# A change to a kernel

A Trainium2 kernel in Tile. Each change is traced through the code before it is run; then its result is given, and at the end why.

## The inputs

From the reference program:

~~~python
D_MODEL = 1024
BATCH = 1
SEQ = 1024
DEPTH = 1
DEC_BATCH = 8
DEC_SEQ = 8
PAST_LEN = 4096
PAGE_SIZE = 128
N_HEADS = 8
N_KV_HEADS = 2
HEAD_DIM = 64
GQA_GROUP = N_HEADS // N_KV_HEADS
IDX_HEADS = 8
IDX_DIM = 64
TOPK_MAX = 256
Q_BLOCK = 128
GLA_HEADS = 4
GLA_DK_TOT = D_MODEL // 2
GLA_DV_TOT = D_MODEL
GLA_DK = GLA_DK_TOT // GLA_HEADS
GLA_DV = GLA_DV_TOT // GLA_HEADS
GATE_RANK = 16
GATE_TAU = 16.0
GLA_CHUNK = 64
D_FF = 4 * D_MODEL
NORM_EPS = 1e-5
DN_ALPHA = (2 * DEPTH) ** 0.25
DN_BETA = (8 * DEPTH) ** -0.25
PROJ_SPLITS = (
    ('q_a', N_HEADS * HEAD_DIM),
    ('k_a', N_KV_HEADS * HEAD_DIM),
    ('v_a', N_KV_HEADS * HEAD_DIM),
    ('q_i', IDX_HEADS * IDX_DIM),
    ('k_i', IDX_DIM),
    ('w_i', IDX_HEADS),
    ('q_b', GLA_DK_TOT),
    ('k_b', GLA_DK_TOT),
    ('v_b', GLA_DV_TOT),
    ('g_b', GLA_DV_TOT),
    ('a_b', GATE_RANK),
    ('gate_a', D_MODEL),
    ('gate_b', D_MODEL),
)
kernel_name = 'dsa_gla_gated_hybrid_step'
def setup_inputs(seed: int = 0) -> dict:
    key = jax.random.key(seed)
    ks = jax.random.split(key, 24)
    f32 = jnp.float32
    n_pages = PAST_LEN // PAGE_SIZE
    used = DEC_BATCH * n_pages
    n_pool = used + max(1, used // 4)
    def nrm(k, shape, scale):
        return jax.random.normal(k, shape, f32) * scale
    page_table = jax.random.permutation(ks[0], n_pool)[:used].reshape(DEC_BATCH, n_pages).astype(jnp.int32)
    return {
        'x_prompt': nrm(ks[1], (BATCH, SEQ, D_MODEL), 1.0),
        'x_sample': nrm(ks[2], (DEC_BATCH, DEC_SEQ, D_MODEL), 1.0),
        'cache_k': nrm(ks[3], (DEPTH, n_pool, PAGE_SIZE, N_KV_HEADS, HEAD_DIM), 1.0),
        'cache_v': nrm(ks[4], (DEPTH, n_pool, PAGE_SIZE, N_KV_HEADS, HEAD_DIM), 1.0),
        'cache_kidx': nrm(ks[5], (DEPTH, n_pool, PAGE_SIZE, IDX_DIM), 1.0),
        'state_gla': nrm(ks[6], (DEPTH, DEC_BATCH, GLA_HEADS, GLA_DK, GLA_DV), 0.5),
        'page_table': page_table,
        'w_in': nrm(ks[7], (DEPTH, D_MODEL, D_IN), D_MODEL ** -0.5),
        'w_alpha2': nrm(ks[8], (DEPTH, GATE_RANK, GLA_DK_TOT), GATE_RANK ** -0.5),
        'b_alpha': nrm(ks[9], (DEPTH, GLA_DK_TOT), 0.1),
        'gla_norm_g': 1.0 + nrm(ks[10], (DEPTH, GLA_DV), 0.02),
        'w_attn_o': nrm(ks[11], (DEPTH, N_HEADS * HEAD_DIM, D_MODEL), (N_HEADS * HEAD_DIM) ** -0.5),
        'w_gla_o': nrm(ks[12], (DEPTH, GLA_DV_TOT, D_MODEL), GLA_DV_TOT ** -0.5),
        'w_out': nrm(ks[13], (DEPTH, D_MODEL, D_MODEL), DN_BETA * D_MODEL ** -0.5),
        'ln1_g': 1.0 + nrm(ks[14], (DEPTH, D_MODEL), 0.02),
        'ln1_b': nrm(ks[15], (DEPTH, D_MODEL), 0.02),
        'w_ff1': nrm(ks[16], (DEPTH, D_MODEL, D_FF), D_MODEL ** -0.5),
        'w_ff2': nrm(ks[17], (DEPTH, D_FF, D_MODEL), DN_BETA * D_FF ** -0.5),
        'ln2_g': 1.0 + nrm(ks[18], (DEPTH, D_MODEL), 0.02),
        'ln2_b': nrm(ks[19], (DEPTH, D_MODEL), 0.02),
    }
def setup_inputs(seed=0):
    import zlib
    import numpy as np
    out = dict(_drawn_inputs(seed))
    spreads = {}
    factors = {'gla_norm_g': 25.03,
     'ln1_g': 2.757,
     'ln1_b': 2.762,
     'ln2_g': 8.436,
     'ln2_b': 8.232,
     'cache_k': 3.815,
     'cache_v': 2.992,
     'cache_kidx': 3.147}
    for name, (base, spread) in spreads.items():
        noise = np.random.default_rng([zlib.crc32(name.encode()), seed]).standard_normal(out[name].shape)
        drawn = base * np.exp(spread * noise) if base else spread * noise
        out[name] = __import__('jax').numpy.asarray(drawn.astype(out[name].dtype))
    for name, factor in factors.items():
        out[name] = (out[name] * factor).astype(out[name].dtype)
    return out
~~~

## The kernel

This version passes the check below. Parts that the changes do not touch are left out, as marked.

~~~python
from collections import deque
from contextlib import ExitStack
import numpy as np
import concourse.bacc as bacc
import concourse.bass as bass
import concourse.tile as tile
from concourse import bass_utils, mybir
from concourse._compat import with_exitstack
from concourse.masks import make_identity
F32 = mybir.dt.float32
F32R = mybir.dt.float32r
BF = mybir.dt.bfloat16
# ... lines 13 to 15 left out
OP = mybir.AluOpType
# ... lines 17 to 19 left out
P = 128
TP = 1024
TS = 64
T = TP + TS
# ... lines 24 to 31 left out
CH = ((0, 384), (384, 384), (768, 320))
# ... lines 33 to 35 left out
NPG = 34
QIS = 4
NPX = 8
NBP = 32
NBS = 6
NRW = 6
NBW = 5
NCW = 8
KFIRST = 6
NSM = 6
NSH = 6
KAHEAD = 2
NGA = 2
IAHEAD = 3
IFROM = 7
LATE_I = 1.5
VAHEAD = 1
SCRATCH = 4096
OBLEAD = 1
OBFLY = 3
NAHL = 4
OBLATE = -9.0
GAHEAD = 2
BLEAD = 1
DEEP = 2
TS_SLACK = 3.0
# ... lines 62 to 70 left out
M_GL = 0.0
# ... lines 72 to 77 left out
WLATE = 4.0
def f32(ap):
    return ap.bitcast(F32)
# ... lines 81 to 84 left out
class Clock:
    def __init__(self, uses):
        self.uses, self.left, self.seen, self.key = uses, {}, {}, {}
        self.free, self.owed, self.short = {}, {}, []
        self.t = dict.fromkeys(("pe", "dve", "act", "pool", "sp"), 0.0)
        self.ring = {}
        self.fly = deque(maxlen=8)
        self.written = {}
        self.used = {}
        self.after = {}
# ... lines 95 to 98 left out
        self.pinned = set()
    def take(self, tile, name, tag, bufs):
        k = (name, self.seen.get((name, None), 0))
        self.seen[name, None] = k[1] + 1
        n = tile.tensor.name
        self.key[n] = k
        self.seen[k] = 0
        if self.uses:
            free = self.free.setdefault(tag, [0.0] * bufs)
            self.left[n] = (self.uses.get(k, 0), tag)
            if free:
                t = min(free)
                free.remove(t)
            else:
                t = self.t["pe"] + 3.0
                self.owed[tag] = self.owed.get(tag, 0) + 1
                self.short.append((tag, name))
            self.after[n] = t
        return tile
# ... lines 118 to 143 left out
    def bank(self, tile):
        name = tile.tensor.name
        self.psum.add(name)
        free = [i for i in range(8) if self.banks[i] is None or self.banks[i] not in self.pinned]
        i = min(free, key=lambda i: self.used.get(self.banks[i], 0.0))
        self.after[name] = self.used.get(self.banks[i], 0.0)
        self.banks[i] = name
# ... lines 151 to 158 left out
            return 0.069 + n * {"reciprocal": 0.00625, "tensor_tensor_scan": 0.0021}.get(op, 0.00104) + 0.06 * (aps > 3)
# ... lines 160 to 179 left out
        outs = [k[n] for n in ("out", "accum_out") if isinstance(k.get(n), bass.AP)]
# ... lines 181 to 190 left out
        held = e in self.shared and self.locks(e, op, outs, ins)
# ... lines 192 to 222 left out
        self.clock, self.raw, self.name = clock, raw, name
# ... lines 224 to 231 left out
    def __init__(self, clock, gen, engines=("dve", "act"), slack=2.0, margin=None):
        self.clock, self.gen, self.engines, self.slack = clock, gen, engines, slack
        self.margin = MARGIN if margin is None else margin
        self.need, self.cond, self.done = (), None, False
# ... lines 236 to 253 left out
        self.clock = clock
        self.streams = []
    def add(self, gen, engines=("dve", "act"), slack=2.0, margin=None, at=None):
        s = Stream(self.clock, gen, engines, slack, margin)
        self.streams.insert(len(self.streams) if at is None else at, s)
        return s
    def run(self, until):
        c = self.clock
        while not all(s.done for s in list(until)):
# ... lines 263 to 280 left out
def hybrid_step(ctx, tc, A, O, uses):
    nc = tc.nc
    clock = Clock(uses)
    eng = [Engine(clock, r, n) for r, n in ((nc.tensor, "pe"), (nc.vector, "dve"), (nc.scalar, "act"), (nc.gpsimd, "pool"), (nc.sync, "sp"))]
    pe, dve, act, pool, sp = eng
    psum = ctx.enter_context(tc.tile_pool(name="psum", bufs=8, space=PSUM))
    dram = ctx.enter_context(tc.tile_pool(name="dram", bufs=1, space=DRAM))
    consts = ctx.enter_context(tc.tile_pool(name="consts", bufs=1))
    both = ctx.enter_context(tc.tile_pool(name="both", bufs=1))
# ... lines 290 to 293 left out
    ob_s = [dram.tile([P, T], F32, name=f"ob_s{f}") for f in range(8)]
# ... lines 295 to 297 left out
    def bank(name, pin=False):
        t = psum.tile([P, 512], F32, name=name, tag="bank", bufs=8)
        clock.bank(t)
        if pin:
            clock.pinned.add(t.tensor.name)
        return t
    def unpin(t):
        clock.pinned.discard(t.tensor.name)
    def const(name, shape, dt=F32):
        return consts.tile(shape, dt, name=name, tag=name, bufs=1)
    def xpage(name, dt=F32, shape=(P, 2, 384)):
        return clock.take(both.tile(list(shape), dt, name=name, tag="px", bufs=NPX), name, "px", NPX)
# ... lines 310 to 321 left out
def front(ph, tc, env, A, O):
    nc = tc.nc
    clock = env["clock"]
    pe, dve, act, pool, sp = env["eng"]
    bank, unpin, const, idf = env["bank"], env["unpin"], env["const"], env["idf"]
    qa_s, ka_s, va_s, ob_s, at_s, ga_s = (env[n] for n in ("qa_s", "ka_s", "va_s", "ob_s", "at_s", "ga_s"))
    pgs = ph.enter_context(tc.tile_pool(name="pgs", bufs=1))
    env["deep"] = 1 << 30
    env["alone"] = ()
    gpool = ph.enter_context(tc.tile_pool(name="csg", bufs=1))
    phase = ph.enter_context(ExitStack())
    cs = [phase.enter_context(tc.tile_pool(name="csa", bufs=1, reuse_waits="tile"))]
    order = Order(clock)
    def page(name, dt=F32, shape=None):
        return clock.take(pgs.tile(shape or [P, T], dt, name=name, tag="pg", bufs=NPG), name, "pg", NPG)
    def small(name, n=512, dt=F32, p=P):
        if n * (1 if dt == I8 else 4) <= 1024:
            return clock.take(pgs.tile([p, n], dt, name=name, tag="sh", bufs=NSH), name, "sh", NSH)
        return clock.take(pgs.tile([p, n], dt, name=name, tag="sm", bufs=NSM), name, "sm", NSM)
    def tiny(name, n=8, dt=F32, p=P):
        return clock.take(pgs.tile([p, n], dt, name=name, tag="ty", bufs=24), name, "ty", 24)
    def cst(name, shape, dt=F32):
        return clock.take(cs[0].tile(shape, dt, name=name, tag=name, bufs=1), name, "cst " + name, 1)
    def csg(name, shape, dt=F32):
        return clock.take(gpool.tile(shape, dt, name=name, tag=name, bufs=1), name, "csg " + name, 1)
    def sub(out, a, b, late=0.0):
        n = out.free_size() if callable(out.free_size) else out.free_size
        if clock.t["pool"] + 0.0021 * n < clock.t["dve"] + 0.00104 * n + late:
# ... lines 350 to 355 stand in the diff
            act.activation(x, x, AF.Copy, scale=r)
        else:
# ... lines 358 to 364 left out
    def w_load(i):
        src, kt, m = jobs[i][0]
        pages = []
        for k0 in range(0, kt, 1024 // m):
            kn = min(1024 // m, kt - k0)
            r = page(f"wr{i}_{k0}", F32, [P, kn, m])
            sp.dma_start(r, src[:, k0:k0 + kn, :])
            pages.append([r, None, kn])
        wt[i] = pages
    def w_split(i):
        for n, e in enumerate(wt[i]):
            r = e[0]
# ... lines 377 to 384 stand in the diff
            while state["dma"] <= min(state["split"] + (1 if i < env["deep"] else 2), len(jobs) - 1):
                w_load(state["dma"])
                state["dma"] += 1
# ... lines 388 to 393 stand in the diff
                ls.append(l[:, k, :])
        return hs, ls
    W1 = A["w1"]
    jobs.append([(W1[4], 8, P), None, None])
    jobs.append([(W1[0], 8, P), None, None])
    w_load(0)
    state["dma"] = 1
# ... lines 401 to 403 left out
    for c, (c0, n) in enumerate(CH):
# ... lines 405 to 449 left out
    for c, (c0, n) in enumerate(CH):
# ... lines 451 to 486 left out
    for _ in range(NGA):
# ... lines 488 to 493 left out
    gn5 = csg("gn5", [P, 2])
# ... lines 495 to 518 left out
        dve.tensor_scalar(gn5, gn5, 0.5, None, op0=OP.mult)
# ... lines 520 to 531 left out
    def fmajor(w, c, name):
        c0, n = CH[c]
        ps = bank(name, True)
        yield from mm3(ps[:, :n], w[0], w[1], [x[:, c0:c0 + n] for x in xh], [x[:, c0:c0 + n] for x in xl])
        unpin(ps)
# ... lines 537 to 542 left out
    wtok = cst("wtok", [P, 8, 8])
    def to_stacks(ps, c, st):
        c0, n = CH[c]
# ... lines 546 to 554 stand in the diff
        def run(w):
# ... lines 556 to 562 stand in the diff
    def misc_job(w):
        for c in range(3):
            c0, n = CH[c]
# ... lines 566 to 576 left out
        sp.dma_start(O["kidxT"], misc[0:64])
        flags.add("misc")
    flags = set()
    def wtok_job():
        yield lambda: "misc" in flags
        yield [misc]
        pw = bank("pw")
        for t in range(8):
            pe.transpose(pw[:, t * 8:(t + 1) * 8], misc[96:104, t * P:(t + 1) * P], idf[96:104, 96:104])
        act.activation(wtok, pw[:, :64].rearrange("p (a b) -> p a b", b=8), AF.Copy, scale=float(np.float32(8.0 ** -0.5)))
    def qa_job(f):
        def run(w):
# ... lines 589 to 595 stand in the diff
    scp = {}
    qz = page("qz", F32R, [P, 4, 2, P])
    def idx_prompt():
        yield lambda: s_wtok.done
        for grp in ((7,), (6,), (5,), (4, 2)):
            pg = page(f"sc{grp[0]}")
            o = 0
            for qt in grp:
                scp[qt] = pg[:, o:o + (qt + 1) * P]
# ... lines 605 to 607 left out
        for h in range(8):
            yield lambda: h in qis
            q = qis.pop(h)
# ... lines 611 to 640 left out
    def idx_sample():
# ... lines 642 to 662 left out
        yield lambda: s_pg.done and "scores" in flags
# ... lines 664 to 668 left out
        yield lambda: s_ip.done
        def chunk(p, kh, kl, n):
            ps = bank("pss")
            pe.matmul(ps[:, :n], qz[:, p, 0, :], kh, start=True, stop=False)
            pe.matmul(ps[:, :n], qz[:, p, 0, :], kl, start=False, stop=False)
            pe.matmul(ps[:, :n], qz[:, p, 1, :], kh, start=False, stop=True)
# ... lines 675 to 684 stand in the diff
        for qq in range(4):
            po = [bank("po0", True), bank("po1", True)]
            pend = None
            for p in range(4):
# ... lines 689 to 694 left out
                kh, kl = raw.pop(n)
                for e in range(2):
                    s = slice(e * 512, e * 512 + 512)
# ... lines 698 to 706 stand in the diff
            for e in range(2):
                o = ss[qq % 2][own, e * 512:(e + 1) * 512]
                act.activation(o, po[e][oth], AF.Copy)
                dve.tensor_tensor(o, o, po[e][own], op=OP.add)
                unpin(po[e])
# ... lines 712 to 717 stand in the diff
        yield [po]
        t1 = small("t1", 64, p=64)
# ... lines 720 to 727 left out
    def ka_job(w):
        st = [page(f"ka{i}", F32R) for i in range(4)]
        for c in range(3):
            c0, n = CH[c]
            s = slice(c0, c0 + n)
# ... lines 733 to 758 left out
        order.add(va_tail(vf.pop(0)), at=0)
    def va_tail(vf):
        yield [vf]
        for i in range(2):
            vp = page(f"vp{i}", F32R, [P, 4, 2, 2, 64])
            pt = bank("pvt")
# ... lines 765 to 772 left out
        pt = bank("pvt")
# ... lines 774 to 776 left out
    mk = {}
    MKP = ((7, 6), (5, 4, 2), (3, 1, 0))
    class Grp:
        def __init__(self, name, tiles, sign=0, cst_=None):
# ... lines 781 to 828 left out
        dve.scalar_tensor_tensor(out, eq[:, :w], -1.0, gt[:, :w], op0=OP.add, op1=OP.add)
        yield ()
    ACT_SEARCH = (6, 5, 3)
    DVE_SEARCH = (7, 4, 2)
    def masks(g, qts, gte):
        for i, grp in enumerate(MKP if not mk else ()):
            msk = page(f"msk{i}", BF, [P, 2 * T])
            o = 0
            for qt in grp:
                mk[qt] = msk[:, o:o + (qt + 1) * P]
                o += (qt + 1) * P
        for j, qt in enumerate(qts):
            yield from fin(scp[qt], g.u[:, j:j + 1].bitcast(F32), mk[qt], gte)
            pool.tensor_scalar(mk[qt], mk[qt], BIG, None, op0=OP.mult)
    def top_first():
        yield lambda: s_ip.done
# ... lines 845 to 916 left out
        ps = pairs(prt[:, 0:2])
# ... lines 918 to 934 left out
        ps = pairs(prt[:, 0:2])
# ... lines 936 to 1026 left out
    def gla(h):
# ... lines 1028 to 1032 left out
        ps = bank("psas")
# ... lines 1034 to 1038 left out
        act.activation(kts[:TS], ps[:TS, P:2 * P], AF.Copy)
        dve.tensor_sub(kts[TS:], ps[:TS, P:2 * P], f32(kts[:TS]))
        vh, vl = small("gvh", 256, F32R), small("gvl", 256, F32R)
# ... lines 1042 to 1047 stand in the diff
        def half(i):
            st[i] = page(f"gst{i}", F32, [P, 4, 256])
            sp.dma_start(st[i], A["state"][4 * i:4 * i + 4, h].rearrange("b k v -> k b v"))
        half(0)
        def sample():
# ... lines 1053 to 1056 left out
            for i in range(2):
                kz = small("gkz", 512, F32R).rearrange("p (a b) -> p a b", b=P)
                pool.tensor_tensor(kz, f32(kts)[:, None, :].to_broadcast([P, 4, P]),
                                   brow[:, 4 * i:4 * i + 4, None].to_broadcast([P, 4, P]), op=OP.mult)
                yield [st[i], qz]
                for b in range(4):
                    pe.matmul(po[:TS, :256], qz[:, 4 * i + b, :], st[i][:, b, :], start=False, stop=i == 1 and b == 3)
# ... lines 1064 to 1085 stand in the diff
                s = slice((4 * i + j) * P, (4 * i + j + 1) * P)
                pe.matmul(ps[:, j * P:(j + 1) * P], k[:, s], q[:, s], start=True, stop=True)
            at = small("gat", 512).rearrange("p (a b) -> p a b", b=P)
            act.activation(at, ps.rearrange("p (a b) -> p a b", b=P), AF.Copy)
            pool.affine_select(at, at, pattern=[[0, 4], [1, P]], compare_op=OP.is_ge, fill=0.0, base=0, channel_multiplier=-1)
            yield ()
            ps = bank("pskt")
            for j in range(4):
                s = slice((4 * i + j) * P, (4 * i + j + 1) * P)
                pe.transpose(ps[:, j * P:(j + 1) * P], k[:, s], idf)
            kt = small("gkt", 512).rearrange("p (a b) -> p a b", b=P)
            act.activation(kt, ps.rearrange("p (a b) -> p a b", b=P), AF.Copy)
            return at, kt
        smp = sample()
        S = Sm = None
        at, kt = yield from quads(0)
        for ci in range(8):
# ... lines 1103 to 1105 left out
            pu = bank("pu")
            pe.matmul(pu[:, :256], kt[:, ci % 4, :], v, start=True, stop=True)
            po = bank("po", True)
            pe.matmul(po[:, :256], at[:, ci % 4, :], v, start=True, stop=ci == 0)
            u = small("u", 256)
            act.activation(u, pu[:, :256], AF.Copy, scale=g["lm"][:, ci:ci + 1])
# ... lines 1112 to 1118 left out
                pe.matmul(po[:, :256], q[:, s], Sm, start=False, stop=True)
            unpin(po)
            if ci == 0:
# ... lines 1122 to 1131 stand in the diff
            act.activation(v, po[:, :256], AF.Copy)
            if ci == 3:
                at, kt = at2, kt2
        yield from smp
        sp.dma_start(O["gla_p"][h], S)
# ... lines 1137 to 1142 left out
        for _ in range(4):
# ... lines 1144 to 1147 left out
        for ci in range(9):
            v = (va, vb)[ci // 4][:, ci % 4, :] if ci < 8 else vs[:TS]
            m = P if ci < 8 else TS
            act.activation(v, v, AF.Copy, scale=y[:m, ci:ci + 1])
# ... lines 1152 to 1157 stand in the diff
            o = g["o"]
            js = slice(j * P, (j + 1) * P)
            for c in range(3):
                c0, n = CH[c]
                pg = yield from fmajor(w, c, f"gb{h}{j}_{c}")
                t = small("gt")
                act.activation(t[:, :n], pg[:, :n], AF.Tanh, scale=0.5)
                po = bank("pot")
                for tt in range(c0 // P, (c0 + n + P - 1) // P):
                    x0 = tt * P - c0
                    if tt < 8:
# ... lines 1169 to 1178 stand in the diff
            for c in range(3):
                c0, n = CH[c]
                ps = yield from fmajor(w, c, f"gate{i}{f}_{c}")
# ... lines 1182 to 1188 left out
    def loadq(i):
        if i < len(units):
            qt, hp = units[i]
            qs[i] = clock.take(cs[0].tile([P, 2, P], F32R, name=f"qq{qt}{hp}", tag="qq", bufs=3), f"qq{qt}{hp}", "qq", 3)
# ... lines 1193 to 1201 left out
    def at_load():
        yield lambda: s_gl.done and s_tp.done and s_tq.done and state["job"] >= mark["start"]
        phase.close()
        cs[0] = ph.enter_context(tc.tile_pool(name="csb", bufs=1, reuse_waits="tile"))
# ... lines 1206 to 1208 left out
    def at_soft():
        yield lambda: ("v", 0) in kv
        def expo(x):
            p, mx, w = x[2], x[3], (x[0][0] + 1) * P
            act.activation(p[:, :w], p[:, :w], AF.Exp, scale=0.125, bias=mx[:, 2:3], accum_out=mx[:, 3:4])
# ... lines 1214 to 1219 stand in the diff
                soft.append((x[0], [d[2] for d in done]))
                done.clear()
        done = []
        fly = deque()
        for i, (qt, hp) in enumerate(units):
            yield lambda: len(soft) < 2
            loadq(i + 2)
            q = qs.pop(i)
# ... lines 1228 to 1235 left out
            for h in range(2):
                p = pair[:, h] if w <= 512 else page("pp", F32, [P, TP])
                mx = tiny("mx", 4)
                for j in range(nk):
# ... lines 1240 to 1245 left out
                    dve.tensor_tensor_reduce(out=p[:, k0:k0 + n], in0=ps[:, :n], in1=mk[qt][:, k0:k0 + n], scale=1.0, scalar=NEG,
# ... lines 1247 to 1250 left out
                fly.append(((qt, hp), h, p, mx))
                if len(fly) > 1:
                    yield [fly[-2][3][:, 2:3]]
# ... lines 1254 to 1266 stand in the diff
            yield [po]
# ... lines 1268 to 1284 stand in the diff
                if tails[0][1] is None:
                    tails.popleft()
        for _ in units:
            yield lambda: len(soft) > 0
            (qt, hp), pd = soft[0]
            vp = kv["v", hp // 2]
            po = bank("pov", True)[:, :256]
            pend = deque()
            def flush(kt, m, hl, last):
                for j in range(m):
                    for e in range(2):
                        pe.matmul(po, vp[:, kt + j], hl[:, e, 256 * j:256 * j + 256],
                                  start=kt + j + e == 0, stop=last and j == m - 1 and e == 1)
            for kt in range(0, qt + 1, 2):
                yield pd
                m = min(2, qt + 1 - kt)
                pt = bank("ppt")[:, :256 * m]
                for j in range(m):
                    for h in range(2):
# ... lines 1304 to 1323 stand in the diff
            yield tails[0][1]
            step()
    qsc = float(np.float32(P ** -0.5))
    jobs[0][1] = misc_job
    def job(src, run, cond=None):
        jobs.append([src, run, cond])
# ... lines 1330 to 1332 left out
    for f in range(1, 4):
        job(wtile(f), qi_job(f), lambda f=f: len(qis) <= QIS)
    job(wtile(5), ka_job)
    job(wtile(6), va_job)
# ... lines 1337 to 1340 left out
        for _ in range(n):
# ... lines 1342 to 1345 left out
    for h in range(4):
        job(wtile(11 + 2 * h), qkb_job(h, "q", qsc))
        job(wtile(12 + 2 * h), qkb_job(h, "k", 1.0))
        job((A["wvb"][h], 8, 256), vb_job(h))
        more_gates(0)
        if h:
            mark["start"] = len(jobs) + 2
            for j in range(2):
                job(wtile(19 + 2 * (h - 1) + j), g_job(h - 1, j), lambda h=h: "o" in G[h - 1])
    more_gates(NGATE)
    for j in range(2):
        job(wtile(25 + j), g_job(3, j), lambda: "o" in G[3])
    more_gates(16)
    ob = []
    late = deque()
    merge_at = len(jobs)
# ... lines 1362 to 1368 stand in the diff
                if j == 0:
                    obr.append(page(f"obl{k}", F32R))
                if len(fly) >= OBFLY:
                    yield [fly.popleft()]
                sp.dma_start(f32(obr[k][:, s]), ob_s[k][:, s])
                fly.append(f32(obr[k][:, s]))
                gone.append((k, s))
    def ob_split():
        for c, (c0, n) in enumerate(CH):
            s = slice(c0, c0 + n)
# ... lines 1379 to 1414 left out
    at = {}
    mix_at = len(jobs)
# ... lines 1417 to 1441 left out
        ps = bank("pma", True)[:, :CH[c][1]]
        r = [at[k, c] for k in range(4)]
        yield from mm3(ps, w[0], w[1], [x[0] for x in r], [x[1] for x in r])
        unpin(ps)
        g, t = gp.pop(i)
        dve.scalar_tensor_tensor(g, g, 1.0, ps, op0=OP.add, op1=OP.mult)
# ... lines 1448 to 1493 left out
    def main():
# ... lines 1495 to 1506 left out
        while late:
            late.popleft()()
    def heads():
        for h in range(4):
            yield from gla(h)
    def decays():
        for h in range(4):
            g = G[h]
            yield lambda: s_la.done and "q" in g and "k" in g and (h < 2 or "o" in G[h - 2])
            yield from gla_pre(h)
            g["pre"] = True
    s_wtok = order.add(wtok_job(), engines=())
    s_va = []
# ... lines 1520 to 1530 stand in the diff
    order.add(ob_load(), engines=(), at=0)
    order.add(ob_split(), slack=1.0, at=2)
    s_pv = order.add(at_pv(), margin=M_PV, at=1)
    s_sf = order.add(at_soft(), margin=M_SF, at=2)
    env.update(ka_n=ka_n, v_n=v_n, ix_k=ix_k, ix_v=ix_v, p_b=p_b, p_q=p_q)
    order.run([s_ip, s_is])
    order.run(list(order.streams))
def back(ph, tc, env, A, O):
    nc = tc.nc
    pe, dve, act, pool, sp = env["eng"]
    clock, bank, unpin, const, lnp = (env[n] for n in ("clock", "bank", "unpin", "const", "lnp"))
    idf = env["idf"]
    order = Order(clock)
    at_s, ga_s = env["at_s"], env["ga_s"]
    ka_n, v_n, ix_k, ix_v, p_b, p_q = (env[n] for n in ("ka_n", "v_n", "ix_k", "ix_v", "p_b", "p_q"))
    pgs = ph.enter_context(tc.tile_pool(name="bpg", bufs=1, reuse_waits="tile"))
    def page(name, dt=F32R):
        return clock.take(pgs.tile([P, 2, 384], dt, name=name, tag="pg", bufs=NBP), name, "bpg", NBP)
    xpage = env["xpage"]
    def wide(name, dt=F32R, shape=(P, 2, 512)):
        return clock.take(pgs.tile(list(shape), dt, name=name, tag="cw", bufs=NCW), name, "bcw", NCW)
    def small(name, dt=F32):
        return clock.take(pgs.tile([P, 384], dt, name=name, tag="sm", bufs=NBS), name, "bsm", NBS)
    def own(name, shape, dt=F32, bufs=1):
        return clock.take(pgs.tile(shape, dt, name=name, tag=name, bufs=bufs), name, "own " + name, bufs)
    def sub(out, a, b):
        n = out.free_size() if callable(out.free_size) else out.free_size
        if clock.t["pool"] + 0.0021 * n < clock.t["dve"] + 0.00104 * n:
            pool.tensor_tensor(out, a, b, op=OP.subtract)
        else:
            dve.tensor_sub(out, a, b)
    for name, shape, bufs in (("cw", [P, 2, 512], NCW), ("pg", [P, 2, 384], NBP), ("sm", [P, 384], NBS), ("bw", [P, 2, 512], NBW)):
        pgs.tile(shape, F32, name=f"first_{name}", tag=name, bufs=bufs)
    on = own("on", [P, P])
# ... lines 1565 to 1567 left out
    class Weights:
# ... lines 1569 to 1571 left out
        def add(self, src, k):
            self.src.append((src, k))
            return len(self.src) - 1
        def load(self):
            i = self.split + len(self.raw)
            src, kt = self.src[i]
# ... lines 1578 to 1602 left out
        def get(self, i, splits=1, raws=4):
            self.ahead(i, splits, raws)
            ts = self.t.pop(i)
            return [t[:, 0, k, :] for t in ts for k in range(4)], [t[:, 1, k, :] for t in ts for k in range(4)]
    def w_tile(name, dt, shape):
        return clock.take(pgs.tile(shape, dt, name=name, tag="bw", bufs=NBW), name, "bbw", NBW)
# ... lines 1609 to 1615 left out
    def mm3(ps, w, r, ks=None):
# ... lines 1617 to 1625 left out
    def ln(c, z, s, gi, emit, tag):
# ... lines 1627 to 1633 left out
        s2 = small("ls2")
        off = sorted({0, P, n - P})
# ... lines 1636 to 1638 left out
        for f in range(9):
            if f < 8:
                dve.tensor_tensor(z[f], z[f], pm[:, :n], op=OP.subtract)
            if q is not None:
                e, x = (pool, s3) if f in (4, 6) else (dve, s2)
                e.tensor_tensor(x[:, :n], x[:, :n], q[:, :n], op=OP.add)
            if f < 8:
                q = small("lq") if f > 1 else None
                act.activation((q if f > 1 else s3 if f else s2)[:, :n], z[f], AF.Square)
            yield ()
        dve.tensor_tensor(s2[:, :n], s2[:, :n], s3[:, :n], op=OP.add)
        yield [s2[:, :n]]
        pv = bank("plv")
        for j, o in enumerate(off):
            pe.matmul(pv[:, j:j + 1], s2[:, o:o + P], on[:, :1], start=True, stop=True)
        yield [pv[:, :3]]
        r3 = clock.take(pgs.tile([P, 4], F32, name="lr", tag="r3", bufs=2), "lr", "r3", 2)
        act.activation(r3[:, :3], pv[:, :3], AF.Sqrt, bias=eps)
        yield [r3[:, :3]]
        dve.reciprocal(r3[:, :3], r3[:, :3])
        yield [r3[:, :3]]
        r = bank("plr", True)
        for j, o in enumerate(off):
            pe.matmul(r[:, o:o + P], r3[:, j:j + 1].to_broadcast([P, P]), idf, start=True, stop=True)
        yield [r[:, :n]]
        run = []
        for f in range(10):
            if f < 8:
                dve.scalar_tensor_tensor(z[f], z[f], lnp[:, gi, f:f + 1], r[:, :n], op0=OP.mult, op1=OP.mult)
                run.append(emit(f, z[f], lnp[:, gi + 1, f:f + 1]))
# ... lines 1669 to 1671 left out
        unpin(r)
        normed.add((tag, c))
    norms = []
    def norm(*a):
        norms.append(order.add(ln(*a), at=sum(not x.done for x in norms)))
    def ln_last(c, z, gi, emit):
        n = CH[c][1]
        off = sorted({0, P, n - P})
# ... lines 1680 to 1686 left out
        pe.matmul(pm[:, :n], on, s, start=True, stop=True)
        m0 = small("lm")[:, :n]
        act.activation(m0, pm[:, :n], AF.Copy, scale=2.0)
        for f in (6, 7):
            x = acc[f // 2, c][:, f % 2, :n]
            pool.tensor_tensor(x, x, m0, op=OP.subtract)
        flags.add("shifted")
        s2, sd = small("ls2")[:, :n], small("lsd")[:, :n]
        pv, pd = bank("plv", True), bank("pld", True)
        for f in range(8):
            yield lambda: len(z) > f
            if f < 6:
                yield [z[f]]
                dve.tensor_tensor(z[f], z[f], m0, op=OP.subtract)
            q = small("lq")[:, :n] if f else s2
            yield [z[f]]
            act.activation(q, z[f], AF.Square)
            if 0 < f < 7:
                pool.tensor_tensor(s2, s2, q, op=OP.add)
            if f == 5:
                dve.tensor_tensor(sd, z[4], z[5], op=OP.add)
            if f == 6:
                pool.tensor_tensor(sd, sd, z[6], op=OP.add)
                yield [s2, sd]
                pe.matmul(pd[:, :n], on, sd, start=True, stop=False)
        yield [q]
        for j, o in enumerate(off):
            for i, (x, y) in enumerate(((s2, q), (sd, z[7]))):
                pe.matmul(pv[:, 3 * i + j:3 * i + j + 1], x[:, o:o + P], on[:, :1], start=True, stop=False)
                pe.matmul(pv[:, 3 * i + j:3 * i + j + 1], y[:, o:o + P], on[:, :1], start=False, stop=True)
        pe.matmul(pd[:, :n], on, z[7], start=False, stop=True)
        unpin(pv)
        unpin(pd)
        yield [pv[:, :6]]
        r3 = clock.take(pgs.tile([P, 4], F32, name="lr", tag="r3", bufs=2), "lr", "r3", 2)
        v3 = clock.take(pgs.tile([P, 4], F32, name="lr", tag="r3", bufs=2), "lr", "r3", 2)
        dve.tensor_copy(v3[:, :3], pv[:, 3:6])
        dve.tensor_tensor(v3[:, :3], v3[:, :3], v3[:, :3], op=OP.mult)
        dve.tensor_tensor(v3[:, :3], pv[:, :3], v3[:, :3], op=OP.subtract)
        act.activation(r3[:, :3], v3[:, :3], AF.Sqrt, bias=eps)
        ds = small("lds")[:, :n]
        act.activation(ds, pd[:, :n], AF.Copy)
        dve.tensor_tensor(z[0], z[0], pd[:, :n], op=OP.subtract)
        dve.reciprocal(r3[:, :3], r3[:, :3])
        for f in (5, 6, 7):
            pool.tensor_tensor(z[f], z[f], ds, op=OP.subtract)
        for f in range(1, 5):
            dve.tensor_tensor(z[f], z[f], pd[:, :n], op=OP.subtract)
        r = bank("plr", True)
        for j, o in enumerate(off):
            pe.matmul(r[:, o:o + P], r3[:, j:j + 1].to_broadcast([P, P]), idf, start=True, stop=True)
        for f in range(8):
            dve.scalar_tensor_tensor(z[f], z[f], lnp[:, gi, f:f + 1], r[:, :n], op0=OP.mult, op1=OP.mult)
            yield from emit(f, z[f], lnp[:, gi + 1, f:f + 1])
        unpin(r)
    def add(s, z, f):
        if f == 1:
            pool.tensor_tensor(s, z[0], z[1], op=OP.add)
        elif f:
            pool.tensor_tensor(s, s, z[f], op=OP.add)
    def emit_h(c):
        n = CH[c][1]
# ... lines 1749 to 1757 left out
        c0, n = CH[c]
# ... lines 1759 to 1784 left out
        for _ in range(7):
# ... lines 1786 to 1969 left out
        hl = [small(f"tahl{e}", F32R)[:, :4 * TS] for e in range(2)]
# ... lines 1971 to 1992 left out
        at = []
# ... lines 1994 to 2021 left out
        ps = [bank("pf1", True) for _ in ws]
# ... lines 2023 to 2038 left out
        ps = bank("pf1", True)
# ... lines 2040 to 2054 left out
        ps = [bank("pf2", True) for _ in ws]
# ... lines 2056 to 2064 left out
        ps = bank("pf2", True)
# ... lines 2066 to 2081 left out
        c0, n = CH[c]
# ... lines 2083 to 2150 left out
    order.add(at_values(), margin=M_VA)
    order.add(at_scores(), margin=M_SC)
    order.add(merge(), margin=M_SD)
    order.add(main(), engines=())
# ... lines 2155 to 2169 left out
    cols = [w_in[:, c["q_i"]:c["q_i"] + 512], misc, w_in[:, c["k_a"]:c["k_a"] + 256], w_in[:, :512]]
# ... lines 2171 to 2194 left out
OUT = {"yT": (8, P, T), "kaT": (P, T), "vaT": (P, T), "kidxT": (64, T), "gla_p": (4, P, 256), "gla_s": (8, 4, P, 256)}
# ... lines 2196 to 2198 left out
    O = {k: nc.dram_tensor(k, s, F32, kind="ExternalOutput").ap() for k, s in OUT.items()}
# ... lines 2200 to 2206 left out
    uses = build(arrays, {})[1]
# ... lines 2208 to 2221 left out
~~~

## The check

Each version is built for the chip and then run in the instruction-level simulator with its race detector on. The run must end, and the outputs must be finite and agree with the reference within bounds. A version can fail by a data race, a semaphore race, a deadlock, NaN or inf, wrong values, a read of memory that it has not written, or a refusal by the build. The simulator fills memory that was never written with NaN and refuses most reads of bytes that still belong to an earlier tile. Tile gives a tile its slot at its first write; tiles of one tag take their slots in the order in which the code first writes them, while other ready work may be reordered; a deadlock over slots is found when the kernel is built.

## Change 1, to the kernel above

~~~diff
--- before.py
+++ after.py
@@ -350,6 +350,14 @@
             pool.tensor_tensor(out, a, b, op=OP.subtract)
         else:
             dve.tensor_sub(out, a, b)
+    live = []
+    def task(gen):
+        live[:] = [x for x in live if not x.done]
+        live.append(order.add(gen, engines=(), at=len(live)))
+        return gen
+    def force(gen):
+        for _ in gen:
+            pass
     def scale_rows(x, r):
         n = x.free_size() if callable(x.free_size) else x.free_size
         if clock.t["act"] + n / 1200 < clock.t["dve"] + n * 0.00052:
@@ -377,8 +385,12 @@
             h = page(f"wh{i}_{n}", F32R, list(r.shape))
             l = page(f"wl{i}_{n}", F32R, list(r.shape))
             act.activation(h, r, AF.Copy)
-            sub(l, r, f32(h), WLATE if 1 < state["job"] < mix_at - 1 else 0.0)
+            owed.setdefault(i, []).append(task(w_low(l, r, h)))
             e[0], e[1] = h, l
+    owed = {}
+    def w_low(l, r, h):
+        yield [f32(h)]
+        sub(l, r, f32(h), WLATE if 1 < state["job"] < mix_at - 1 else 0.0)
     state = {"dma": 0, "split": 0, "job": 0}
     def w_get(i):
         while state["split"] <= min(i + (i not in env["alone"]), len(jobs) - 1):
@@ -388,6 +400,8 @@
             w_split(state["split"])
             state["split"] += 1
         hs, ls = [], []
+        for x in owed.pop(i, ()):
+            force(x)
         for h, l, kn in wt.pop(i):
             for k in range(kn):
                 hs.append(h[:, k, :])
@@ -546,9 +560,14 @@
         for e in range(2):
             own, oth = slice(e * 64, e * 64 + 64), slice(64 - e * 64, 128 - e * 64)
             act.activation(st[e][own, c0:c0 + n], ps[own, :n], AF.Copy)
-        for e in range(2):
-            own, oth = slice(e * 64, e * 64 + 64), slice(64 - e * 64, 128 - e * 64)
-            dve.tensor_sub(st[e][oth, c0:c0 + n], ps[own, :n], f32(st[e][own, c0:c0 + n]))
+        clock.pinned.add(ps.tensor.name)
+        def low():
+            for e in range(2):
+                own, oth = slice(e * 64, e * 64 + 64), slice(64 - e * 64, 128 - e * 64)
+                yield [f32(st[e][own, c0:c0 + n])]
+                dve.tensor_sub(st[e][oth, c0:c0 + n], ps[own, :n], f32(st[e][own, c0:c0 + n]))
+            unpin(ps)
+        return task(low())
     qis = {}
     kkn = cst("kkn", [P, 2, TS], F32R)
     def qi_job(f):
@@ -556,7 +575,9 @@
             st = [page(f"qi{2 * f + e}", F32R) for e in range(2)]
             for c in range(3):
                 ps = yield from fmajor(w, c, f"qi{f}_{c}")
-                to_stacks(ps, c, st)
+                low = to_stacks(ps, c, st)
+            yield lambda: f32(st[1]) is not None
+            force(low)
             for e in range(2):
                 qis[2 * f + e] = st[e]
         return run
@@ -589,7 +610,8 @@
             st = [page(f"qa{2 * f + e}", F32R) for e in range(2)]
             for c in range(3):
                 ps = yield from fmajor(w, c, f"qa{f}_{c}")
-                to_stacks(ps, c, st)
+                low = to_stacks(ps, c, st)
+            force(low)
             for e in range(2):
                 sp.dma_start(f32(qa_s[2 * f + e]), f32(st[e]))
         return run
@@ -675,10 +697,14 @@
             rh = small("rh", dt=F32R)
             rl = small("rl", dt=F32R)
             act.activation(rh[:, :n], ps[:, :n], AF.Relu)
-            dve.scalar_tensor_tensor(rl[:, :n], ps[:, :n], 0.0, f32(rh[:, :n]), op0=OP.max, op1=OP.subtract)
-            return rh, rl
+            clock.pinned.add(ps.tensor.name)
+            def low():
+                yield [f32(rh[:, :n])]
+                dve.scalar_tensor_tensor(rl[:, :n], ps[:, :n], 0.0, f32(rh[:, :n]), op0=OP.max, op1=OP.subtract)
+                unpin(ps)
+            return rh, rl, task(low())
         def sums(p, r, n, po, first, last):
-            rh, rl = r
+            rh, rl = r[:2]
             w = wsel[:, p].rearrange("p e b -> p (e b)")
             pe.matmul(po[:, :n], w, rh[:, :n], start=first, stop=False)
             pe.matmul(po[:, :n], w, rl[:, :n], start=False, stop=last)
@@ -698,9 +724,11 @@
                     yield [kh[:, s], kl[:, s], qz]
                     r = chunk(p, kh[:, s], kl[:, s], 512)
                     if pend:
+                        force(pend[1][2])
                         yield [pend[1][1]]
                         sums(*pend)
                     pend = (p, r, 512, po[e], p == 0, p == 3)
+            force(pend[1][2])
             yield [pend[1][1]]
             sums(*pend)
             own, oth = (slice(r, r + 64) for r in ((0, 64) if qq < 2 else (64, 0)))
@@ -712,6 +740,7 @@
         po = bank("po2", True)
         for p in range(4):
             r = chunk(p, kkn[:, 0], kkn[:, 1], 64)
+            force(r[2])
             yield [r[1][:, :64]]
             sums(p, r, 64, po, p == 0, p == 3)
         unpin(po)
@@ -1042,6 +1071,7 @@
         for r in (0, TS):
             act.activation(vh[r:r + TS], vs[:TS], AF.Copy)
         dve.tensor_sub(vl[:TS], vs[:TS], f32(vh[:TS]))
+        pool.memset(f32(vl[TS:]), 0.0)
         qz = small("gqz", 512).rearrange("p (a b) -> p a b", b=TS)
         pool.tensor_tensor(qz, q[:, None, TP:T].to_broadcast([P, 8, TS]), bcol, op=OP.mult)
         st = {}
@@ -1064,22 +1094,29 @@
                 if i == 0:
                     half(1)
                 for j in range(2):
-                    yield [kz, vh, vl[:TS]]
+                    yield [kz, vh, vl]
                     pu = bank("pus")
                     for x in range(2):
                         pe.matmul(pu[:, x * 256:(x + 1) * 256], kz[:, 2 * j + x, :], vh, start=True, stop=False)
-                        pe.matmul(pu[:, x * 256:(x + 1) * 256], kz[:TS, 2 * j + x, :], vl[:TS], start=False, stop=True)
+                        pe.matmul(pu[:, x * 256:(x + 1) * 256], kz[:, 2 * j + x, :], vl, start=False, stop=True)
+                    us = []
                     for x in range(2):
                         b = 2 * j + x
                         la = g["lasts"][:, 4 * i + b:4 * i + b + 1]
                         u = small("us", 256)
                         act.activation(u, pu[:, x * 256:(x + 1) * 256], AF.Copy, scale=la)
-                        dve.scalar_tensor_tensor(st[i][:, b, :], st[i][:, b, :], la, u, op0=OP.mult, op1=OP.add)
-                sp.dma_start(O["gla_s"][4 * i:4 * i + 4, h].rearrange("b k v -> k b v"), st[i])
+                        us.append((u, st[i][:, b, :], la))
+                    task(update(us, O["gla_s"][4 * i:4 * i + 4, h].rearrange("b k v -> k b v") if j else None, st[i]))
             unpin(po)
             yield [po]
             act.activation(vs[:TS], po[:TS, :256], AF.Square, accum_out=ssq[:TS, 8:9])
             act.activation(vs[:TS], po[:TS, :256], AF.Copy)
+        def update(us, out, t):
+            for u, x, la in us:
+                yield [u]
+                dve.scalar_tensor_tensor(x, x, la, u, op0=OP.mult, op1=OP.add)
+            if out is not None:
+                sp.dma_start(out, t)
         def quads(i):
             ps = bank("psat")
             for j in range(4):
@@ -1122,10 +1159,12 @@
                 S = u
             else:
                 S2 = small("S", 256)
+                yield [u]
                 dve.scalar_tensor_tensor(S2, S, g["last"][:, ci:ci + 1], u, op0=OP.mult, op1=OP.add)
                 S = S2
             if ci < 7:
                 Sm = small("Sm", 256)
+                yield [S]
                 act.activation(Sm, S, AF.Copy, scale=g["mid"][:, ci + 1:ci + 2])
             yield [po]
             act.activation(v, po[:, :256], AF.Square, accum_out=ssq[:, ci:ci + 1])
@@ -1152,6 +1191,7 @@
             if ci % 3 == 2:
                 yield ()
         g["o"] = (va, vb, vs)
+    outs = [0]
     def g_job(h, j):
         def run(w):
             g = G[h]
@@ -1169,10 +1209,20 @@
                         pe.transpose(po[:, x0:x0 + P], o[tt // 4][:, tt % 4, js], idf)
                     else:
                         pe.transpose(po[:, x0:x0 + TS], o[2][:TS, js], idf[:TS, :TS])
-                dve.scalar_tensor_tensor(t[:, :n], t[:, :n], 1.0, pg[:, :n], op0=OP.add, op1=OP.mult)
-                dve.scalar_tensor_tensor(t[:, :n], po[:, :n], gn5[:, j:j + 1], t[:, :n], op0=OP.mult, op1=OP.mult)
-                sp.dma_start(ob_s[2 * h + j][:, c0:c0 + n], t[:, :n])
+                for x in (pg, po):
+                    clock.pinned.add(x.tensor.name)
+                task(gated_out(h, j, c, t, pg, po))
         return run
+    def gated_out(h, j, c, t, pg, po):
+        c0, n = CH[c]
+        yield [t[:, :n]]
+        dve.scalar_tensor_tensor(t[:, :n], t[:, :n], 1.0, pg[:, :n], op0=OP.add, op1=OP.mult)
+        unpin(pg)
+        yield [po[:, :n]]
+        dve.scalar_tensor_tensor(t[:, :n], po[:, :n], gn5[:, j:j + 1], t[:, :n], op0=OP.mult, op1=OP.mult)
+        unpin(po)
+        sp.dma_start(ob_s[2 * h + j][:, c0:c0 + n], t[:, :n])
+        outs[0] += 1
     def gate_job(f, i):
         def run(w):
             t = page(f"gate{i}{f}")
@@ -1214,6 +1264,7 @@
         def norm(x):
             rc = tiny("rc", 1)
             dve.reciprocal(rc, x[3][:, 3:4])
+            yield [rc]
             scale_rows(x[2][:, :(x[0][0] + 1) * P], rc)
             done.append((x[0], x[1], x[2]))
             if len(done) == 2:
@@ -1254,13 +1305,13 @@
                     expo(fly[-2])
                 if len(fly) > 2:
                     yield [fly[0][3][:, 3:4]]
-                    norm(fly.popleft())
+                    yield from norm(fly.popleft())
             if i == len(units) - 1:
                 yield [fly[-1][3][:, 2:3]]
                 expo(fly[-1])
                 while fly:
                     yield [fly[0][3][:, 3:4]]
-                    norm(fly.popleft())
+                    yield from norm(fly.popleft())
     def at_pv():
         tails = deque()
         def tail(qt, hp, po):
@@ -1268,17 +1319,23 @@
             o = small("ao", 256)
             t = small("ao2", 256)
             act.activation(t[:64], po[64:128], AF.Copy)
+            yield [t[:64]]
             dve.tensor_tensor(o[:64], po[0:64], t[:64], op=OP.add)
             unpin(po)
             yield [o[:64]]
             hl = clock.take(cs[0].tile([P, 256], F32R, name="ahl", tag="ahl", bufs=NAHL), "ahl", "ahl", NAHL)
             act.activation(hl[0:64], o[:64], AF.Copy)
+            yield [f32(hl[0:64])]
             sub(hl[64:128], o[:64], f32(hl[0:64]))
             yield [hl]
             c, x0 = qt // 3, (qt % 3) * P
             for e in range(2):
                 sp.dma_start(view(f32(at_s[c]), 2 * hp * 64 * 768 + e * 384 + x0, [[768, 64], [64 * 768, 2], [1, P]]),
                              f32(hl[e * 64:e * 64 + 64].rearrange("p (h q) -> p h q", q=P)))
+        def low(hl, pt, m):
+            yield [f32(hl[:, 0, :256 * m])]
+            dve.tensor_sub(hl[:, 1, :256 * m], pt, f32(hl[:, 0, :256 * m]))
+            unpin(pt)
         def step():
             while tails and all(clock.ready(x) <= clock.t["pe"] + 0.3 for x in tails[0][1]):
                 tails[0][1] = next(tails[0][0], None)
@@ -1304,20 +1361,22 @@
                         pe.transpose(pt[:, (2 * j + h) * P:(2 * j + h + 1) * P], pd[h][:, (kt + j) * P:(kt + j + 1) * P], idf)
                 hl = page("phl", F32R, [P, 2, 512])
                 act.activation(hl[:, 0, :256 * m], pt, AF.Copy)
-                dve.tensor_sub(hl[:, 1, :256 * m], pt, f32(hl[:, 0, :256 * m]))
-                pend.append((kt, m, hl))
+                clock.pinned.add(pt.tensor.name)
+                pend.append((kt, m, hl, task(low(hl, pt, m))))
                 step()
                 if len(pend) > 1:
+                    force(pend[0][3])
                     yield [pend[0][2]]
-                    flush(*pend.popleft(), False)
+                    flush(*pend.popleft()[:3], False)
                     step()
             soft.popleft()
             while len(tails) > 1:
                 yield tails[0][1]
                 step()
             while pend:
+                force(pend[0][3])
                 yield [pend[0][2]]
-                flush(*pend.popleft(), not pend)
+                flush(*pend.popleft()[:3], not pend)
             tails.append([tail(qt, hp, po), ()])
             kv["pv"] = kv.get("pv", 0) + 1
         while tails:
@@ -1362,7 +1421,7 @@
     mark["search"] = merge_at + SEARCH
     obr, gone = [], []
     def ob_load():
-        yield lambda: state["job"] >= merge_at - OBLEAD
+        yield lambda: state["job"] >= merge_at - OBLEAD and outs[0] == 24
         fly = deque()
         for j, s in enumerate((slice(0, 384), slice(384, T))):
             for k in range(8):
@@ -1520,11 +1579,11 @@
     s_pg = order.add(pages_in_order(), engines=())
     s_ip = order.add(idx_prompt(), margin=M_IP)
     s_is = order.add(idx_sample(), margin=M_IS)
+    s_gl = order.add(heads(), margin=M_GL)
+    order.add(decays(), margin=M_GL)
     s_tq = order.add(top_second(), engines=("act",), slack=1.0)
     s_tp = order.add(top_first(), engines=("dve",), slack=1.0)
     s_la = order.add(later(), engines=("dve",), slack=0.5)
-    s_gl = order.add(heads(), margin=M_GL)
-    order.add(decays(), margin=M_GL)
     s_ts = order.add(top_sample(), slack=TS_SLACK, margin=M_TS)
     s_main = order.add(main(), engines=())
     order.add(at_load(), at=0)
~~~

### Trace

1. Hunks, in order.
- `task`, `force`, `live`: a generator becomes a stream near the front of the order, or is run out on the spot.
- `w_split`, `w_get`: the low part `l` (tag `pg`) is written by a deferred `w_low`, kept in `owed`.
- `to_stacks`, `qi_job`, `qa_job`: low halves of the stacks deferred, PSUM `ps` pinned until then.
- `chunk`, `sums` and the index loops: `rl` (tag `sm`) deferred, `ps` pinned.
- `gla`: `vl[TS:]` zeroed, second matmul takes 128 rows; state updates deferred, `us` (tag `sh`) held in pairs; more yields.
- `g_job`: gated output deferred into `gated_out`, counter `outs`, banks `pg` and `po` pinned.
- `at_soft`, `at_pv`: `norm` becomes a generator, `tail` yields more, low of `hl` deferred, `pt` pinned.
- `ob_load` waits on `outs[0] == 24`; heads and decays are added earlier.

2. `force(gen)` is `for _ in gen: pass`. The same generator belongs to a stream, which later finds it exhausted. Each generator is forced from another stream's body, so none is re-entered while running. A low that ran by itself makes its force a no-op, so no `unpin` runs twice in a harmful way; it is a `discard` anyway.

3. Weights. Can a matmul take `l` before it is written? `w_get` runs `for x in owed.pop(i, ()): force(x)` ahead of `wt.pop(i)`, and every page appends its own task under `owed.setdefault(i, [])`. All pages of job i are covered. `h`, `l` and `r` arrive as arguments, so loop rebinding does no harm. `r` stays live until `w_low`, and the clock's use count sees that. Tag order within `pg` moves: the next raw page can be first-written ahead of `l`. Since `page(...)` takes the slot in the model at the old place, the number of pages taken at once grows only by the short delay of `r`. The take shortage logic is partly left out; no printed line shows a cycle.

4. Stacks. `low = to_stacks(ps, c, st)` is overwritten on c = 0, 1, 2, and only the last is forced. Are columns 0:384 and 384:768 of `st[e][oth]` written before the DMA `sp.dma_start(f32(qa_s[...]), f32(st[e]))`? They depend on the streams of c = 0 and 1 having run. Low 0 waits only for two activations of 64 x 384, one ahead of each subtraction; afterwards come the matmuls of two more chunks, three products over eight k-tiles, and `yield from mm3`. Low 1 has one chunk's matmuls, 24 of 320 columns. Tasks sit at the front through `at=len(live)` with `engines=()`, and each activation is well under a microsecond next to several microseconds of matmul. Whether `mm3` yields inside its run stands in left-out lines. In `qi_job` the always-true `yield lambda` gives one more turn. This is the barest place in the change: no line forces lows 0 and 1, but the schedule makes them early.

5. Bank of the stacks. `fmajor` ends in `unpin(ps)` and returns; `to_stacks` makes two activations and then `clock.pinned.add(ps.tensor.name)` with no yield between, so no other stream can call `bank` there. Inside `low`, `own`, `oth` are its own, `c0`, `n`, `ps` are bound per call. Closed.

6. Index chunks, qq loop: trip 0 makes r0, pend = r0. Trip 1 makes r1, then `force(pend[1][2])` writes rl0 before `sums`. After trip 7 the last force precedes the last `sums`. `rh, rl = r[:2]` matches the triple, and `po2` has its own `force(r[2])`. Pinned at most: po0, po1 and two chunks, four, plus a job's one or two. Eight banks suffice on that count.

7. Sample matmul. `vl` is [128, 256]; `dve.tensor_sub(vl[:TS], ...)` writes rows 0 to 63 and `pool.memset(f32(vl[TS:]), 0.0)` rows 64 to 127, both before `yield [kz, vh, vl]`. SBUF is open to GpSimd; the start partition is 64. `kz` is written over all 128 rows from `kts`, whose upper rows hold the finite low part, so the new rows add low times zero. The sum equals the old one. Does a 4-byte zero written through an F32 view upset an F32R matmul? Zero is exact, and F32 views of F32R tiles are also written by `sp.dma_start(f32(obr[k][:, s]), ...)`; the Trainium skill does not say whether the builder objects.

8. Updates. For i = 0: j = 0 task updates b 0, 1; j = 1 task updates b 2, 3 and issues the store of all of `st[0]`. Could the store be emitted before task 0? Task 0 was inserted earlier, its `us` tiles were written earlier on ScalarE, which the Trainium skill gives as a strict FIFO, and task 1 must itself wait for later tiles. A reversal would need `va_tail` inserted at 0 in just that interval, and readiness still favours task 0. `us` list and `la` are per call.

9. Slots of `sh`, six: gvh, gvl, S, u and two `us` fill them. S2 then waits for a slot. `update` reads only `us` and `st` and takes no tile, so it is ready work that can run ahead, and it frees two slots. No cycle. The added `yield [u]` and `yield [S]` only delay.

10. Gated output. `pg` and `po` are pinned right after the transposes with no yield since their fill; `gated_out` gets everything as arguments. Could `ob_load` read `ob_s` before the store is issued? Stores number 4 heads x 2 x 3 chunks = 24, and `outs[0] == 24` closes it. The jobs that make them precede `merge_at`, so the wait is met and does not hang.

11. Attention. `norm` is called through `yield from` in both places. In `at_pv` each pend entry is (kt, m, hl, gen); force precedes `yield [pend[0][2]]` and `[:3]` fits `flush(kt, m, hl, last)`; `not pend` is evaluated after the popleft, as before. `tail` keeps `po` pinned until its add. Pins: up to three `pov`, two `ppt`, one job bank, two gated: eight at the most, leaving none, but the tasks drain soon.

12. End of the run. `order.run(list(order.streams))` takes a snapshot, so tasks added later are not awaited. Weight and value lows are forced, gated outputs are counted, and state updates have the whole attention stage to run. Nothing is dropped on the expected schedule.

13. Weighing: the riskiest new access is the read of a stack's columns 0:768, closed only by the chunk matmuls and front priority of step 4; a miss there would be an unwritten read. Slot pressure in `pg` is second. Neither is shown to fail, and the other deferred writes have a force or a count before use. The version is expected to pass.

Verdict before the run: it passes the check (chance of passing: 68 in 100).

### Result

The version deadlocked.

~~~text
DeadlockException: Deadlock detected!
Tile S_3410 (needed by I-3411, InstTensorScalarPtr from kernel.py::227) is waiting for a slot of tag 'sh' of pool 'pgs' (bufs=6); all of that tag's slots are held by S_3359, gvh_3184, gvl_3185, u_3380, us_3387, us_3389.
If the tiles on a line above must be live at the same time, raise bufs= for their tag or give some of them another tag.
  line 2267, in kernel: nc = build(arrays, uses)[0]
  line 2260, in build: with tile.TileContext(nc) as tc:
~~~

## Why change 1 failed

Another version passed the same check. Against the failing version (the hunks that bear on the fault; 7 others are left out):

~~~diff
--- before.py
+++ after.py
@@ -43,7 +43,7 @@
 NCW = 8
 KFIRST = 6
 NSM = 6
-NSH = 6
+NSH = 7
 KAHEAD = 2
 NGA = 2
 IAHEAD = 3
@@ -53,7 +53,7 @@
 SCRATCH = 4096
 OBLEAD = 1
 OBFLY = 3
-NAHL = 4
+NAHL = 3
 OBLATE = -9.0
 GAHEAD = 2
 BLEAD = 1
@@ -355,6 +355,8 @@
         live[:] = [x for x in live if not x.done]
         live.append(order.add(gen, engines=(), at=len(live)))
         return gen
+    def room(tag, n):
+        return lambda: not clock.uses or len(clock.free.get(tag, range(99))) >= n
     def force(gen):
         for _ in gen:
             pass
@@ -1095,7 +1098,8 @@
                     half(1)
                 for j in range(2):
                     yield [kz, vh, vl]
-                    pu = bank("pus")
+                    yield room("sh", 1)
+                    pu = bank("pus", True)
                     for x in range(2):
                         pe.matmul(pu[:, x * 256:(x + 1) * 256], kz[:, 2 * j + x, :], vh, start=True, stop=False)
                         pe.matmul(pu[:, x * 256:(x + 1) * 256], kz[:, 2 * j + x, :], vl, start=False, stop=True)
@@ -1103,9 +1107,12 @@
                     for x in range(2):
                         b = 2 * j + x
                         la = g["lasts"][:, 4 * i + b:4 * i + b + 1]
+                        if x:
+                            yield room("sh", 1)
                         u = small("us", 256)
                         act.activation(u, pu[:, x * 256:(x + 1) * 256], AF.Copy, scale=la)
                         us.append((u, st[i][:, b, :], la))
+                    unpin(pu)
                     task(update(us, O["gla_s"][4 * i:4 * i + 4, h].rearrange("b k v -> k b v") if j else None, st[i]))
             unpin(po)
             yield [po]
~~~

The fault is slot exhaustion in tag `sh`, `bufs=6`. Before the change each `u = small("us", 256)` was read by its `dve.scalar_tensor_tensor` two lines below, with no yield between, so its slot was releasable before `S2` came. The change puts that read into `task(update(us, ...))`, so two `us` tiles stay live across yields.

`heads` can then reach `S2 = small("S", 256)` with these live: old S, gvh, gvl, u, us, us. That is six, exactly the message's list. S and u cannot go, because the waiting I-3411 is what reads them; gvh and gvl serve later matmuls. The `us` pair needs `update`'s DVE reads, which were likely emitted behind I-3411 and so could not release a slot (the message does not name them). `take` did not stop this: with no free slot it only sets a modelled time, counts the tag in `owed` and does `self.short.append((tag, name))`, and emission goes on.

`NSH = 7` holds these six plus S2, a cure for this arithmetic. `yield room("sh", 1)` before `pu` and before the second `us` delays emission until the clock's model has a slot. `NAHL` 4 to 3 gives back 256 x 4 = 1024 bytes per partition, the size of the added slot. The rule is the message's own: a first write waits for a slot of its tag.

On a chip. The build stops while the instructions are being ordered, so no program exists and nothing reaches a chip.

The trace in hindsight. Step 9 went wrong after a correct count. It filled six `sh` slots and had S2 wait, then closed with "it is ready work that can run ahead, and it frees two slots. No cycle." That assumed the update's DVE reads would always be scheduled ahead of the blocked S2 instruction, also on DVE, though `update` is a stream that emits them only when resumed after `yield [u]`. It took for granted that ready work may be reordered, but this kernel runs under `tc.manual_schedule()`, where each engine, DVE included, issues its instructions in the order in which the kernel wrote them.

The printed code showed the danger: the old text read `us` at once, the new text after a yield, while `S2` is written from another point of the same job. `take` shows that a full tag only adds 3.0 to a modelled time, so nothing there holds S2 back for a slot. The demand of seven against `NSH = 6` was there to read.

Step 13 then ranked slot pressure in `pg` and left `sh` out. Its claim that the other deferred writes have a force or a count before use was also too wide, since `update` has neither. The accesses named as riskiest in step 4 did not produce this result.

To carry over. When a tile's last read is moved into a deferred task, count the tag's live tiles at every later first write in the same job, with that read still unissued. Under `tc.manual_schedule()`, if the count plus the new tile exceeds `bufs`, do not rely on reordering to free a slot.
